# A change to a kernel

A Trainium2 kernel in raw Bass. Each change is traced through the code before it is run; then its result is given, and at the end why.

## The inputs

From the reference program:

~~~python
D_MODEL = 1024
BATCH = 1
SEQ = 512
DEPTH = 1
MEM_LEN = 256
POOL_WINDOWS = (2, 4, 8, 16)
POOL_GROUPS = 4
POOL_GROUP_DIM = D_MODEL // 8
POOL_DIM = POOL_GROUPS * POOL_GROUP_DIM
MLA_HEADS = 8
QK_NOPE_DIM = 128
QK_ROPE_DIM = 64
V_HEAD_DIM = 128
Q_LORA_RANK = 384
KV_LORA_RANK = 256
MLA_V_DIM = MLA_HEADS * V_HEAD_DIM
ROPE_THETA = 10000.0
Q_BLOCK = 128
XATTN_HEADS = 4
XATTN_HEAD_DIM = 128
XATTN_DIM = XATTN_HEADS * XATTN_HEAD_DIM
N_BRANCHES = 3
IN_SPLIT_SIZES = (POOL_DIM, Q_LORA_RANK, KV_LORA_RANK, QK_ROPE_DIM, XATTN_DIM, N_BRANCHES * D_MODEL)
D_IN = sum(IN_SPLIT_SIZES)
N_GROUPS = 4
EXPERTS_PER_GROUP = 8
N_EXPERTS = N_GROUPS * EXPERTS_PER_GROUP
TOP_K = 2
D_EXPERT = D_MODEL // 4
MOE_BLOCK = 128
RMS_EPS = 1e-6
NEG_INF = -1e30
DEPTH_2 = 2
HEAD_DIM = 64
A_Q_HEADS = 8
A_KV_HEADS = 2
WINDOW = 128
B_HEADS = 8
WIN_ROWS = 8
WIN_COLS = 16
QCOLS = 16
KCOLS = QCOLS + WIN_COLS
C_Q_HEADS = 8
C_KV_HEADS = 2
A_Q = A_Q_HEADS * HEAD_DIM
BRANCH_WIDTH = A_Q
def setup_inputs(seed=0):
    out = dict(first_inputs(seed))
    for name, value in second_inputs(seed + 1).items():
        if name != "x":
            out[name + "_2"] = value
    return out
def setup_inputs(seed=0):
    import zlib
    import numpy as np
    out = dict(_drawn_inputs(seed))
    spreads = {}
    factors = {'gate_b': 3.481,
     'q_norm_g': 3.494,
     'mem_norm_g': 3.924,
     'b_router_group': 5.914,
     'b_router_expert': 4.364,
     'ffn1_norm_2': 4.73,
     'mix_norm_2': 8.0,
     'sink_a_2': 8.0,
     'rpb_b_2': 6.037,
     'qnorm_c_2': 8.0,
     'knorm_c_2': 8.0,
     'ffn2_norm_2': 4.974,
     'final_norm_2': 2.728}
    for name, (base, spread) in spreads.items():
        noise = np.random.default_rng([zlib.crc32(name.encode()), seed]).standard_normal(out[name].shape)
        drawn = base * np.exp(spread * noise) if base else spread * noise
        out[name] = __import__('jax').numpy.asarray(drawn.astype(out[name].dtype))
    for name, factor in factors.items():
        out[name] = (out[name] * factor).astype(out[name].dtype)
    return out
~~~

## The kernel

This version passes the check below. Parts that the changes do not touch are left out, as marked.

~~~python
import math
from contextlib import ExitStack, contextmanager
import numpy as np
import concourse.bass as bass
from concourse import mybir
F32 = mybir.dt.float32
F32R = mybir.dt.float32r
I32 = mybir.dt.int32
ALU = mybir.AluOpType
ACT = mybir.ActivationFunctionType
AX = mybir.AxisListType
P = 128
# ... lines 13 to 20 left out
N_ACC = 4
# ... lines 22 to 24 left out
WIN_COLS = 16
# ... lines 26 to 65 left out
class Tally:
# ... lines 67 to 70 left out
    def now(self, name):
        value = self.n.get(name, 0)
        for register, per in self.open:
            if per.get(name, 0):
                value = register * per[name] + value
        return value
    def next(self, name, k=1):
        self.n[name] = self.n.get(name, 0) + k
        return self.now(name)
    def half(self, name, plus):
        value = (self.n.get(name, 0) + plus) // 2
# ... lines 82 to 84 left out
    def acc(self, b=None):
        if b is None:
# ... lines 87 to 89 left out
    def loop(self, eng, times, first=0, **per):
        per = {(("acc", int(k[3:])) if k.startswith("acc") else k): v for k, v in per.items()}
        assert per["panel"] % 2 == 0, "a loop's body takes panels from both slots alike"
        before = dict(self.n)
# ... lines 94 to 98 left out
        did_all = {k: self.n.get(k, 0) - before.get(k, 0) for k in set(self.n) | set(before)}
        wrong = {k: did for k, did in did_all.items() if did not in (0, per.get(k, 0))}
        assert not wrong, f"the body of a loop counts {wrong}"
        for k, did in did_all.items():
            if did:
                self.n[k] = before.get(k, 0) + did * times
# ... lines 105 to 116 left out
PAIRED_LOOP = dict(panel=6, acc0=4, acc1=2, acc2=4, acc3=4, q=2, raw=2, tab0=2, tab1=2, p_max=20, p_scores=20,
                   p_turned=20, p_exp=20, p_copied=10, p_inverse=10, p_spread=4, parts=4)
# ... lines 119 to 121 left out
CLOSING_LOOP = dict(panel=6, acc0=4, acc1=2, acc2=2, acc3=4, q=2, raw=2, tab0=2, tab1=2, p_max=16, p_scores=16,
                    p_turned=16, p_exp=16, p_copied=8, p_inverse=8, p_spread=2, parts=2)
# ... lines 124 to 155 left out
def build(nc, mem, x, meta, positions, tables, g1, g2, tab, w8, w11, wexp, y, rows_in, rows_out):
# ... lines 157 to 161 left out
    with ctx:
        X = sb("X", [P, DC, L])
        at = nc.sbuf_base
        h_hi = sb("h_hi", [P, DC, L], F32R)
        e_h_hi = nc.alloc_sbuf_tensor_at("e_h_hi", [P, 2 * W_COLS], F32, offset=at)
        at = nc.sbuf_base
        h_lo = sb("h_lo", [P, DC, L], F32R)
        e_h_lo = nc.alloc_sbuf_tensor_at("e_h_lo", [P, 2 * W_COLS], F32, offset=at)
        at = nc.sbuf_base
        hid_hi = sb("hid_hi", [P, HID, L], F32R)
        e_hid_hi = nc.alloc_sbuf_tensor_at("e_hid_hi", [P, PARTS * W_COLS], F32, offset=at)
        at = nc.sbuf_base
# ... lines 174 to 177 left out
        at = nc.sbuf_base
        w_hi = sb("w_hi", [P, 2, WIDE * P], F32R)
        e_w_hi = nc.alloc_sbuf_tensor_at("e_w_hi", [P, W_COLS], F32, offset=at)
        at = nc.sbuf_base
# ... lines 182 to 203 left out
        ps = ctx.enter_context(nc.psum_tensor("ps", [P, 2 * N_ACC, BANK], F32))
# ... lines 205 to 229 left out
        hi_done = sem("hi_done")
        lo_done = sem("lo_done")
        acc_full = [sem(f"acc_full{i}") for i in range(N_ACC)]
# ... lines 233 to 269 left out
        e_in = [[sem(f"e_in{i}_{j}") for j in range(2 * PARTS)] for i in range(2)]
# ... lines 271 to 299 left out
        def grouped_pairs(kind, meta=True):
            windowed = kind == "a"
            pairs = []
            for j in range(4):
                for i in range(4):
# ... lines 305 to 307 left out
                    pairs.append(Pair(
# ... lines 309 to 312 left out
                        lambda h, bank, i=i: ps[rows_of_head(h), bank, P * i:P * (i + 1)],
# ... lines 314 to 318 left out
            last = 1 if windowed else 4
            n = P * last
            pairs.append(Pair(
                4 * META, lambda h: aux_flat[rows_of_head(h), META_QUERIES:META_QUERIES + P],
                [(lambda h, lo=META + P * k, hi=META + min(P * (k + 2), n): kb[rows_of_head(h), 0, lo:hi], P * k)
                 for k in range(0, last, 2)] + [(lambda h: kb[rows_of_head(h), 0, 0:META], n)],
                n + META, list(range(last)) + [META_TILE], lambda h, at: ps[rows_of_head(h), 2 * ACC_T + 1, at:at + 4 * META],
# ... lines 326 to 330 left out
        def blocked_pairs(meta=True):
            pairs = []
            for b in range(4):
                cols = slice(BLOCK_FROM[b], BLOCK_FROM[b] + KEY_COLS)
                table = lambda h, b=b: aux[:, h, TABLE_COLS * BLOCK_TYPE[b]:TABLE_COLS * (BLOCK_TYPE[b] + 1)]
                pairs.append(Pair(
# ... lines 337 to 340 left out
                    lambda h, bank, b=b: in_blocks(ps[rows_of_head(h), bank, :])[:, :, WIN_COLS * b:WIN_COLS * (b + 1)],
# ... lines 342 to 380 left out
            steps = []
            for half in range(2):
                for i in range(4):
                    n = P * (i + 1)
                    tok = slice(P * i, n)
                    steps.append(Step(
                        P, [(qb[:, half, tok], kb[:, half, 0:n], 0), (qb[:, 2 + half, tok], kr[:, 0:n], 0)], 0, n,
                        [P * j for j in range(i + 1)],
                        [(P * i, 0, P, [vb[:, half, j, :] for j in range(i + 1)], True, True)],
                        192 ** -0.5, "mask", masks[:, SEQ - n:SEQ], opens=i == 0, closes=i == 3, to=half))
            return steps
        def mem_steps():
            steps = []
            for hd in range(2):
                for i in range(4):
                    steps.append(Step(
                        P, [(qb[:, hd, P * i:P * (i + 1)], kb[:, hd, 0:MEM], 0)], 0, MEM, [0, P],
                        [(P * i, 0, P, [vb[:, hd, j, :] for j in range(2)], True, True)],
                        128 ** -0.5, opens=i == 0, closes=i == 3, to=hd))
            return steps
        def out_chunk(kind, base, s):
            where = {"mla": base * 2 + s.to, "mem": base * 2 + (MEM_O + s.to)}[kind]
            return slice(None), bass.ds(where, 1), slice(0, SEQ)
        def stretch(tile, at, n=E_COLS):
            dims = tile[:, :, :] if len(tile.shape) == 3 else tile[:, :, :, :]
            flat_ = dims.rearrange("p a b -> p (a b)") if len(tile.shape) == 3 else dims.rearrange("p a b c -> p (a b c)")
            return flat_[:, at:at + n]
        ident_r = stretch(hid_hi, PARTS * W_COLS, P)
        e_w = [[[tile[:, W_COLS * i:W_COLS * (i + 1)] for i in range(PARTS)] for tile in (e_hid_hi, e_hid_lo)],
               [[stretch(merged, 0, W_COLS), stretch(merged, W_COLS, W_COLS), e_h_hi[:, 0:W_COLS]],
                [e_h_lo[:, 0:W_COLS], e_h_lo[:, W_COLS:2 * W_COLS], e_h_hi[:, W_COLS:2 * W_COLS]]]]
        o_w = [e_w_hi[:, 0:W_COLS], e_w_lo[:, 0:W_COLS]]
        x_rows = [stretch(qb, 0), stretch(qb, E_COLS)]
        y_rows = [stretch(kb, 0), stretch(vb, 0)]
        h_rows = x_rows + y_rows
        x_cols = [stretch(aux, 0), p_all[:, 0:E_COLS], s_all[:, 0:E_COLS]]
        picked = [[stretch(merged, E_COLS * i) for i in range(4)], x_rows + x_cols[0:2]]
        indices = flat(cs[:, :, :]).bitcast(I32)
        row_index, weight_index = indices[:, 0:2 * STEPS], indices[:, 2 * STEPS:2 * STEPS + PARTS * OVERFLOW]
        at_column = stretch(aux, 0).rearrange("p (a c) -> p a c", a=8)
        past = p_all[:, 512:512 + 8 * (STEPS + 1)].rearrange("p (a n) -> p a n", a=8)
        in_step = p_all[:, 768:768 + 8 * STEPS].rearrange("p (a n) -> p a n", a=8)
        at_step = p_all[:, 1024:1024 + 16 * STEPS].rearrange("p (a n) -> p a n", a=8)
        e_act = [t32[:, i, 0:2 * P] for i in range(2)]
        a_cols = [t32[:, 2, 2 * P * i:2 * P * (i + 1)] for i in range(2)]
        o_act, o_cols = (t32[:, i, 2 * P:4 * P] for i in range(2))
        def place(n):
            return 3 * (n // 2) + 2 * (n % 2)
        def o_place(m):
            return 3 * m + 1
        def out_place(n):
            return place(n) - (n == BASE_STEPS - 1)
        def o_out_place(m):
            return o_place(m) + (m == OVERFLOW // 2 - 1)
        def e_used(n, i):
            return (up_used, 2 * n + i + 1) if i < 2 else (down_used, out_place(n) + 1)
        token_root = s_all[:, 440:444]
        logits_turned = p_all[0:N_GROUPS + EXPERTS, 0:SEQ]
        last_root = qb[:, 3, 0:SEQ]
        joint_sum = qb[:, 2, 0:SEQ]
        joint_gain, joint_weight = s_all[:, 448:448 + DC], sinks[:, 0:DC]
        def last_squares(c):
            return merged[:, c, :] if c else kb[:, 0, :]
        def squares_of(c):
            return s_sb[:, 2 * (c % 2), 0:L]
        block = ctx.enter_context(nc.Block())
        @block.tensor
        def _(pe):
            T = Tally()
            def halves(n):
                return [(0, 0, HALF), (1, HALF, HALF)] if n == L else [(0, 0, n)]
            def panel():
                slot = T.n.get("panel", 0) % 2
                pe.wait_ge(lo_done, T.next("panel") + 2)
                return slot
            def take(b=None):
                b, k = T.acc(b)
                pe.wait_ge(acc_free[b], k)
                return b
            def w(slot, j, n=P):
# ... lines 461 to 466 stand in the diff
                    if ready is not None:
                        pe.wait_ge(ready[0], ready[1] + k + 1)
                    for i, (u, v) in enumerate(((wh, ah), (wh, al), (wl, ah))):
                        for bank, at, m in halves(n):
                            ins = pe.matmul(ps[:, 2 * b + bank, 0:m], u, v[:, at:at + m],
                                            start=(k == 0 and i == 0), stop=(k == last and i == 2))
                ins.then_inc(acc_full[b], 1)
            def turn_values(vT, tiles, b=None):
                pe.wait_ge(raw_q, T.next("raw"))
                b = take(b)
                for t, (at, _) in enumerate(tiles):
                    ins = pe.transpose(ps[:, 2 * b + t // 4, P * (t % 4):P * (t % 4 + 1)], vT[:, at:at + P], ident)
                ins.then_inc(acc_full[b], 1)
            def h(k, n, at=0):
                return pair(h_hi, h_lo, k, n, at)
            def h_all(n, at=0):
                return [h(k, n, at) for k in range(DC)]
            def norm_sum(n, src=None):
                pe.wait_ge(sums_ready, T.next("sums"))
                b = take()
                src = merged[:, 0, :] if src is None else src
                for bank, at, m in halves(n):
                    ins = pe.matmul(ps[:, 2 * b + bank, 0:m], ones, src[:, at:at + m], start=True, stop=True)
                ins.then_inc(acc_full[b], 1)
            def small(lhs, rhs, n, b=None):
                pe.wait_ge(raw_q, T.next("raw"))
                b = take(b)
                for bank, at, m in halves(n):
# ... lines 495 to 500 stand in the diff
                pe.wait_ge(q_ready, T.next("q"))
                def scores(t):
                    s, b = steps[t], take(t % 2)
                    out = acc_flat(b)
                    last_of = {col: i for i, (_, _, col) in enumerate(s.scores)}
                    seen = set()
                    for i, (lhs, rhs, col) in enumerate(s.scores):
                        ins = pe.matmul(out[0:s.M, col:col + rhs.shape[-1]], lhs, rhs,
                                        start=col not in seen, stop=last_of[col] == i)
                        seen.add(col)
                    ins.then_inc(acc_full[b], 1)
                def turn(t):
                    s = steps[t]
                    pe.wait_ge(probs_ready, T.next("probs"))
                    take(ACC_T)
                    out = acc_flat(ACC_T)
                    for m, col in enumerate(s.turns):
                        ins = pe.transpose(out[:, P * m:P * (m + 1)], s_sb[:, t % (AHEAD + 1), col:col + P], ident)
                    ins.then_inc(acc_full[ACC_T], 1)
                def sum_values(t):
                    s = steps[t]
                    pe.wait_ge(acc_free[ACC_T], turned[t] + 1)
                    if s.opens:
                        take(ACC_O)
                    out = acc_flat(ACC_O)
                    for col, row, n, tiles, starts, stops in s.values:
                        for m, v in enumerate(tiles):
                            ins = pe.matmul(out[:, col:col + n], v, pT[:, t % 2, m, row:row + n],
                                            start=starts and m == 0, stop=stops and m == len(tiles) - 1)
                    if s.closes:
                        ins.then_inc(acc_full[ACC_O], 1)
                turned = {}
                for t in range(AHEAD):
                    scores(t)
                for t in range(len(steps)):
                    if t + AHEAD < len(steps):
                        scores(t + AHEAD)
                    turn(t)
                    turned[t] = T.now(("acc", ACC_T))
                    if t:
                        sum_values(t - 1)
                sum_values(len(steps) - 1)
            def paired_attention(pairs, shape, begun=None):
                scored, turned, exped = T.now("p_max"), T.now("p_turned"), T.now("p_exp")
                copied, inverted = T.now("p_copied"), T.now("p_inverse")
                for b in (0, 1, ACC_T):
                    pe.wait_ge(acc_free[b], T.now(("acc", b)) + 1)
                def scores(t):
                    s = pairs[t]
                    if shape.wide and t:
                        pe.wait_ge(p_max, scored + 2 * t)
                    elif t > 1:
                        pe.wait_ge(p_max, scored + 2 * (t - 1))
                    for k, (keys, col) in enumerate(s.keys):
                        for h in range(2):
                            rhs = keys(h)
                            n = rhs.shape[-1] if len(rhs.shape) == 2 else rhs.shape[-1] * rhs.shape[-2]
                            ins = pe.matmul(scores_of(shape, t, h)[:, col:col + n], s.query(h), rhs,
                                            start=True, stop=True)
                            if k == len(s.keys) - 1:
                                ins.then_inc(p_scores, 1)
                def turn(t, h):
                    s = pairs[t]
                    pe.wait_ge(p_exp, exped + 2 * t + h + 1)
                    if shape.wide and h:
                        pe.wait_ge(p_copied[0], copied + t + 1)
                    elif t:
                        pe.wait_ge(p_copied[1 if shape.wide else h], copied + t)
                    for m in range(len(s.tiles)):
                        ins = pe.transpose(turned_of(shape, h)[:, P * m:P * (m + 1)],
                                           slot_of(shape, t, h)[:, P * m:P * (m + 1)], ident)
                    ins.then_inc(p_turned, 1)
                def values(t):
                    s = pairs[t]
                    for h in range(2):
                        pe.wait_ge(p_copied[h], copied + t + 1)
                    if s.to == "meta":
                        take(ACC_T)
                        result, spread_to = 2 * P, 3 * P
                    else:
                        if s.opens:
                            take(ACC_O)
                        result, spread_to = 2 * ACC_O, 2 * ACC_O + 1
                    last = len(s.tiles) - 1
                    for m, tile in enumerate(s.tiles):
                        for h in range(2):
                            pe.matmul(s.out(h, result), vb_flat[:, P * tile + 64 * h:P * tile + 64 * h + 64],
                                      p_tiles(shape, t, h)[:, P * m:P * m + s.M], start=m == 0, stop=m == last)
# ... lines 589 to 592 left out
                    if s.closes:
                        ins.then_inc(acc_full[ACC_T if s.to == "meta" else ACC_O], 1)
                scores(0)
                if begun is not None:
                    begun()
                for t in range(len(pairs)):
                    if t + 1 < len(pairs):
                        if begun is not None and pairs[t + 1].late:
                            pe.wait_ge(q_ready, T.now("q") + 1)
                        scores(t + 1)
                    if begun is not None and t == 0:
# ... lines 604 to 613 left out
                T.next("parts", sum(s.closes for s in pairs))
                if begun is not None:
                    T.next("q")
            def merge(n, o_at, deep, written=None, at=0):
                chunks = 2 * BRANCH_CHUNKS if deep else BRANCH_CHUNKS
                acts = [pair(hid_hi, hid_lo, o_at + k, n, at) for k in range(chunks)]
                written = written or (acc_free[ACC_O], T.now(("acc", ACC_O)) + 1)
                with T.loop(pe, 2, **(MERGE8 if deep else MERGE4)):
                    for two in range(2):
                        if deep:
                            for one in range(2):
                                linear(n, h_all(n))
                                pe.wait_ge(*written)
                                linear(n, acts)
                        else:
# ... lines 629 to 631 left out
                            slot = panel()
                            for one in range(2):
                                product(take(), n, [w(slot, 4 * one + k) for k in range(4)], acts)
            def out_proj(n):
                ready = (merged_ready, T.now("merged"))
                T.next("merged", DC)
                for d in range(DC):
                    ready = ready if d == 0 else None
                    linear(n, [pair(hid_hi, hid_lo, k, n) for k in range(DC)], ready)
# ... lines 641 to 644 left out
            for first, n, of in ((0, SEQ, x_squares), (DC, MEM, mem_squares)):
                b = take()
# ... lines 647 to 649 left out
                ins.then_inc(acc_full[b], 1)
# ... lines 651 to 676 left out
            with T.loop(pe, MLA_PAIRS, **MLA_LOOP):
                slot = panel()
                product(take(), SEQ, [w(slot, k) for k in range(3)], cq)
                slot = panel()
                for half in range(2):
                    product(take(), SEQ, [w(slot, 3 * half + k) for k in range(3)], cq)
                small(table("rot64"), t32[:, 2, 0:SEQ], SEQ)
                for one in range(2):
                    slot = panel()
                    for half in range(2):
                        product(take(), SEQ, [w(slot, 2 * half + k) for k in range(2)], ckv)
# ... lines 688 to 696 left out
            slot = panel()
            for g in range(4):
                b = take()
                product(b, SEQ, [w(slot, g)], [pair(hid_hi, hid_lo, O4 + g, SEQ)])
# ... lines 701 to 703 left out
            ready = normed()
            slot = panel()
            b = take()
            n = N_GROUPS + EXPERTS
            for k in range(DC):
                pe.wait_ge(ready[0], ready[1] + (k + 1))
                wh, wl = w(slot, k, n)
                ah, al = h(k, SEQ)
                for i, (u, v) in enumerate(((wh, ah), (wh, al), (wl, ah))):
                    ins = pe.matmul(ps[0:n, 2 * b, :], u, v, start=(k == 0 and i == 0), stop=(k == DC - 1 and i == 2))
            ins.then_inc(acc_full[b], 1)
            pe.wait_ge(sums_ready, T.next("sums"))
            b_sums = take()
            for u in range(4):
                ins = pe.matmul(ps[:, 2 * b_sums, u:u + 1], merged[:, 0, P * u:P * (u + 1)], ones[:, 0:1], start=True, stop=True)
            ins.then_inc(acc_full[b_sums], 1)
            pe.wait_ge(acc_free[b], T.n[("acc", b)] + 1)
            b = take()
            for t in range(4):
                ins = pe.transpose(ps[:, 2 * b, n * t:n * (t + 1)], logits_turned[:, P * t:P * (t + 1)], ident[0:n, 0:n])
            ins.then_inc(acc_full[b], 1)
            pe.wait_ge(ident_ready, 1)
            for t in range(4):
                take(t)
# ... lines 728 to 731 left out
                ins.then_inc(acc_full[t], 1)
            pe.wait_ge(counts_ready, 1)
            pe.wait_ge(route_in, 16)
            b = take()
# ... lines 736 to 742 left out
            ins.then_inc(acc_full[b], 1)
            pe.wait_ge(counts_ready, 2)
            b = take()
            for a in range(8):
                ins = pe.matmul(ps[:, 2 * b, 0:2 * STEPS], at_column[:, a, :], at_step[:, a, :], start=a == 0, stop=a == 7)
            ins.then_inc(acc_full[b], 1)
# ... lines 749 to 755 left out
            def up_half(to, i, x_at, weights):
                for k in range(4 * i, 4 * i + 4):
                    cols = slice(BANK * (k % 4), BANK * (k % 4 + 1))
                    for e in range(2):
                        ins = pe.matmul(ps[CAP * e:CAP * (e + 1), to, :], x_at[:, P * k + CAP * e:P * k + CAP * (e + 1)],
                                        weights[e][:, cols], start=k == 0, stop=k == DC - 1)
                return ins
            def down_rows(a_at, weights):
                for f in range(2):
                    for half in range(2):
                        for e in range(2):
                            at = E_COLS * f + BANK * half
                            ins = pe.matmul(ps[CAP * e:CAP * (e + 1), 4 + half, :], a_at[:, P * f + CAP * e:P * f + CAP * (e + 1)],
                                            weights[e][:, at:at + BANK], start=f == 0, stop=f == 1)
# ... lines 770 to 843 left out
            for b in range(N_ACC):
                take(b)
            for t in range(4):
                pe.wait_ge(summed, t + 1)
                for c in range(DC):
                    ins = pe.transpose(ps[:, c, P * t:P * (t + 1)], picked[0][t][:, P * c:P * (c + 1)], ident)
                    if t == 3 and c % 2:
                        ins.then_inc(acc_full[c // 2], 1)
            b = take()
# ... lines 853 to 860 left out
            ins.then_inc(acc_full[b], 1)
            pe.wait_ge(joint_ready, 1)
            b = take()
            pe.matmul(ps[:, 2 * b, :], ones, joint_sum, start=True, stop=True).then_inc(acc_full[b], 1)
            def ffn(n=L):
                ready = normed()
                for g in range(GROUPS):
# ... lines 868 to 873 left out
                    linear(n, h_all(n), ready if g == 0 else None)
# ... lines 875 to 883 left out
                    def down(ready=None):
                        linear(n, [pair(hid_hi, hid_lo, k, n) for k in range(UNITS)], ready)
# ... lines 886 to 890 left out
            def mixer(n, at):
                meta = n == L
                ready = normed()
                tiles = token_tiles(True)
                for kind in "abc":
                    rot = table("rot64")
                    if kind == "b":
                        with T.loop(pe, 2, **(PAIRED_LOOP if meta else CLOSING_LOOP)):
                            for c in range(2):
# ... lines 900 to 902 left out
                                b = take()
# ... lines 904 to 906 left out
                                ins.then_inc(acc_full[b], 1)
                                b = take(0)
                                pe.transpose(ps[:, 2 * b, 0:P], t32[:, 0, 0:P], ident).then_inc(acc_full[b], 1)
# ... lines 910 to 912 left out
                    else:
                        def head_sums():
                            pe.wait_ge(squares, T.next("squares"))
                            b = take()
                            for bank, at, m in halves(L):
                                ins = pe.matmul(ps[:, 2 * b + bank, 0:m], pairs, squares_of(0)[:, at:at + m],
                                                start=True, stop=True)
                            ins.then_inc(acc_full[b], 1)
                        def query_sums(j):
                            pe.wait_ge(squares, T.next("squares"))
                            b = take()
# ... lines 924 to 930 left out
                            ins.then_inc(acc_full[b], 1)
                        linear(L, h_all(L), ready if kind == "a" else None)
# ... lines 933 to 951 left out
                    merge(n, O4, False, (parts_ready, T.now("parts")), at)
# ... lines 953 to 964 left out
        def _(act):
            T = Tally()
            def split(m, count, width=PANEL):
                slot = m % 2
                act.wait_ge(raw_in[slot], 16 * count + 16)
                act.activation(w_hi[:, slot, 0:width * P], raw[:, slot, 0:width * P], ACT.Copy).then_inc(hi_done, 1)
            def full(b=None):
                b, k = T.acc(b)
                act.wait_ge(acc_full[b], k)
# ... lines 974 to 981 left out
            def norm(n, n_squares=0, src=None, of=D, to_h=False, to=None):
# ... lines 983 to 987 left out
                root(b, as_acc(t32[:, 1, 0:n], n) if to is None else to, n, of)
# ... lines 989 to 992 left out
            def attention(steps, kind, base=0):
                def exps(t):
# ... lines 995 to 999 left out
                    out = s_sb[0:s.M, at, s.lo:s.hi + (s.sink is not None)]
# ... lines 1001 to 1026 left out
            def paired_attention(pairs, shape):
                base, turned = T.now("p_max"), T.now("p_turned")
                def exp(t, h):
# ... lines 1030 to 1032 left out
                    out = slot_of(shape, t, h)[0:s.M, 0:s.n + (s.sink is not None)]
# ... lines 1034 to 1061 left out
            def merge(n, deep, branch=None):
                with T.loop(act, 2, **(MERGE8 if deep else MERGE4)) as i:
                    def gate(d, use):
# ... lines 1065 to 1067 left out
                        if branch is None:
# ... lines 1069 to 1085 left out
            def several(n, then=PANEL):
                for _ in range(n):
# ... lines 1088 to 1126 left out
            with T.loop(act, MLA_PAIRS, **MLA_LOOP) as g:
# ... lines 1128 to 1131 left out
                for _ in range(2):
                    full()
                    last_of_panel()
                for _ in range(2):
# ... lines 1136 to 1322 left out
        def _(ve):
            T = Tally()
            def full(b=None):
                b, k = T.acc(b)
                ve.wait_ge(acc_full[b], k)
# ... lines 1328 to 1361 left out
            def norm_of_summed(n, src, gain, write, layer=None):
                ve.drain().then_inc(sums_ready, 1)
                if layer is not None:
                    ve.wait_ge(layer_in, layer)
                norm_tail(n, src, gain, DC, write)
            def sum_squares(total, tmp, parts):
                ve.tensor_tensor(total, parts[0], parts[0], ALU.mult)
                for part in parts[1:]:
# ... lines 1370 to 1403 left out
            def meta_values(b, bank):
                return ve.tensor_copy(vb_flat[0:META, P * META_TILE:P * (META_TILE + 1)], ps[0:META, 2 * b + bank, 0:P])
# ... lines 1406 to 1415 left out
            def turn_sum(v, tmp, n, outs, cos=None, at=0):
                ve.tensor_tensor(v, v, cs[:, 0, at:at + n] if cos is None else cos, ALU.mult)
# ... lines 1418 to 1420 left out
            low, high = slice(0, 64), slice(64, 128)
# ... lines 1422 to 1468 left out
            def paired_attention(pairs, shape, where, begun=None, later=None):
                scored, turned, exped, kept = T.now("p_scores"), T.now("p_turned"), T.now("p_exp"), T.now("p_spread")
                def first(t, h):
# ... lines 1472 to 1484 left out
                    if s.sink is not None:
# ... lines 1486 to 1520 left out
                if begun is not None:
                    begun()
                for t in range(len(pairs)):
# ... lines 1524 to 1532 left out
                    if later is not None and t == 1:
# ... lines 1534 to 1541 left out
                last = len(pairs) - 1
                if pairs[last - 1].closes:
                    finish(last - 1)
                    settle()
                weigh_out(last)
                finish(last)
# ... lines 1548 to 1597 left out
            def route():
# ... lines 1599 to 1670 left out
                for slot, one in enumerate((one_1, one_2)):
                    for j in range(N_GROUPS):
                        at = picks[:, per * EXPERTS * slot:per * EXPERTS * (slot + 1)]\
# ... lines 1674 to 1852 left out
            with T.loop(ve, MLA_PAIRS, **MLA_LOOP) as g:
# ... lines 1854 to 1856 left out
                rotated(t32[:, 2, 0:SEQ], s_sb[:, 1, 0:SEQ], SEQ,
                       [(low, qb[low, 2, 0:SEQ]), (high, qb[high, 3, 0:SEQ])])
# ... lines 1859 to 2195 left out
        def _(pool):
            T = Tally()
            pool.sem_inc(lo_done, 2)
            for tile in (e_w_hi, e_w_lo):
                pool.memset(tile[:, PANEL * P:WIDE * P], 0.0)
            def low_part(width):
                m = T.n.get("panel", 0)
                slot = m % 2
                pool.wait_ge(hi_done, T.next("panel"))
                cols = slice(0, width * P)
                pool.tensor_tensor(w_lo[:, slot, cols], raw[:, slot, cols], w_hi[:, slot, cols].bitcast(F32),
                                   ALU.subtract).then_inc(lo_done, 1)
# ... lines 2208 to 2273 left out
        def _(sp):
# ... lines 2275 to 2280 left out
            def load(width):
                m = T.n.get("panel", 0)
                sp.wait_ge(lo_done, T.next("panel"))
# ... lines 2284 to 2321 left out
            for t in range(4):
                for slot in range(2):
                    at = SEQ * slot + P * t
                    sp.dma_start(picked[slot][t], rows_out[at:at + P, :]).then_inc(picked_in[t], 16)
# ... lines 2326 to 2345 left out
    at = 0
# ... lines 2347 to 2352 left out
def constant_tables():
    t = np.zeros((P, N_COLUMNS), np.float32)
    def put(name, a):
        at, n = COLUMNS[name]
# ... lines 2357 to 2377 left out
    slot, tile = np.arange(8)[None, :] // 4, np.arange(8)[None, :] % 4
    put("ids", np.concatenate([SEQ * slot + P * tile + p[:, None], P * tile + p[:, None]], axis=1) - NONE)
# ... lines 2380 to 2382 left out
    after = np.where(p[None, :] <= p[:, None], 0, NEG)
    put("causal", np.concatenate([np.zeros((P, SEQ - P)), after], axis=1))
    before = np.where(p[None, :] >= p[:, None], 0, NEG)
# ... lines 2386 to 2400 left out
def weight_stream(a):
# ... lines 2402 to 2455 left out
    for l in range(LAYERS):
# ... lines 2457 to 2463 left out
        at = {"a": 0, "b": 768, "c": 2304}
        gates = 3072
        for n, kind in enumerate("abc"):
# ... lines 2467 to 2492 left out
def laid_out(a):
# ... lines 2494 to 2500 left out
    for b in (0, 1, 3):
        row, col, key_row, key_col = (v.reshape([-1 if i == at else 1 for at in range(4)]) for i, v in enumerate((
# ... lines 2503 to 2506 left out
        at = np.where(seen, (2 * WIN_COLS - 1) * (key_row - row + 7) + off, 15 * (2 * WIN_COLS - 1))
        at = np.broadcast_to(at, (8, WIN_COLS, 8, KEY_COLS)).reshape(P, BLOCK_KEYS)
# ... lines 2509 to 2544 left out
~~~

## The check

Each version is built for the chip and then run in the instruction-level simulator with its race detector on. The run must end, and the outputs must be finite and agree with the reference within bounds. A version can fail by a data race, a semaphore race, a deadlock, NaN or inf, wrong values, a read of memory that it has not written, or a refusal by the build. The simulator fills memory that was never written with NaN and refuses most reads of bytes that still belong to an earlier tile.

## Change 1, to the kernel above

~~~diff
--- before.py
+++ after.py
@@ -461,6 +461,17 @@
                 return w_hi[:, slot, j * n:(j + 1) * n], w_lo[:, slot, j * n:(j + 1) * n]
             def pair(hi, lo, j, n, at=0):
                 return hi[:, j, at:at + n], lo[:, j, at:at + n]
+            def high_then_low(b, n, weights, acts, low):
+                last = len(weights) - 1
+                for k, ((wh, _), parts) in enumerate(zip(weights, acts)):
+                    for i, v in enumerate(parts):
+                        for bank, at, m in halves(n):
+                            pe.matmul(ps[:, 2 * b + bank, 0:m], wh, v[:, at:at + m], start=(k == 0 and i == 0), stop=False)
+                pe.wait_ge(lo_done, low)
+                for k, ((_, wl), (ah, _)) in enumerate(zip(weights, acts)):
+                    for bank, at, m in halves(n):
+                        ins = pe.matmul(ps[:, 2 * b + bank, 0:m], wl, ah[:, at:at + m], start=False, stop=k == last)
+                ins.then_inc(acc_full[b], 1)
             def product(b, n, weights, acts, ready=None):
                 last = len(weights) - 1
                 for k, ((wh, wl), (ah, al)) in enumerate(zip(weights, acts)):
@@ -495,6 +506,12 @@
                     ins = pe.matmul(ps[:, 2 * b + bank, 0:m], lhs, rhs[:, at:at + m], start=True, stop=True)
                 ins.then_inc(acc_full[b], 1)
             def linear(n, acts, ready=None):
+                if ready is None:
+                    slot = T.n.get("panel", 0) % 2
+                    panel_of = T.next("panel") + 2
+                    pe.wait_ge(hi_done, panel_of)
+                    high_then_low(take(), n, [w(slot, k) for k in range(len(acts))], acts, panel_of)
+                    return
                 slot = panel()
                 product(take(), n, [w(slot, k) for k in range(len(acts))], acts, ready)
             def attention(steps):
~~~

### Trace

1. The diff, in order.
 - Hunk 1 adds `high_then_low(b, n, weights, acts, low)` on the tensor queue. It reads `w_hi`, the activation pairs and `w_lo`, writes banks `2*b + bank` of `ps`, waits on `lo_done` in its middle, and increments `acc_full[b]` by 1.
 - Hunk 2 changes `linear`. With `ready is None` it takes the slot and panel count by itself, waits on `hi_done` at `panel_of`, takes an accumulator, and calls `high_then_low`. With `ready` given, the old path through `panel()` and `product` stays.
 - No buffer, shape, pool tag or semaphore is new. `hi_done` gains a second waiter.

2. Arithmetic of the new accumulation. `product` issues, per k, `(wh, ah), (wh, al), (wl, ah)`. The new helper issues wh·ah and wh·al for every k, then wl·ah for every k. Take 8 chunks and n = SEQ = 512: `halves` gives one half if n is not L, so 16 matmuls precede the wait and 8 follow. The set of 24 products is the same; only the fp32 summation order differs. Closed as far as values go.

3. Flags of the group. Question: does a bank lose its partial sum? `start=(k == 0 and i == 0)` holds once per bank, on the first matmul there; for n = L the two halves go to banks 2b and 2b+1, each with its own start. The Trainium skill's page on PSUM says that the first matmul clears the bits of its whole bank and that later ones without the flag add. Every later matmul has `start=False`, and `stop=k == last` lands on the last low product of each bank. The accumulator b is held from `take()` until `acc_full[b]`, and only the low products intervene. Closed.

4. Operands. `wh` and `wl` are the slices `w` returns, `v` and `ah` the F32R activation slices as in `product`. Nothing new in dtype or memory. The final `ins` is the last low matmul; matmuls complete in program order, so one increment covers the group. Closed.

5. What `lo_done` counts. The GpSimd block begins with `pool.sem_inc(lo_done, 2)`, and each `low_part` ends in `.then_inc(lo_done, 1)`. After the low part of panel m (m = 1, 2, 3, ...) its value is m + 2. `panel()` waits `T.next("panel") + 2`: panel 1 needs 3, panel 2 needs 4, panel 50 needs 52. The loader's `sp.wait_ge(lo_done, T.next("panel"))` uses the same offset: panels 1 and 2 load at once against the 2, panel 3 needs 3, meaning that panel 1's raw slot has been consumed. In the new helper `low` is `panel_of` = m + 2, which is right for `lo_done`.

6. What `hi_done` counts. `split` ends with `act.activation(w_hi[...], ..., ACT.Copy).then_inc(hi_done, 1)`, one per panel. Question: does it also start at 2? No printed line adds a preset, and the other waiter settles it: `low_part` does `pool.wait_ge(hi_done, T.next("panel"))` with no offset, and then reads `w_hi[:, slot, cols]`. For panel 1 that is `hi_done >= 1`. If `hi_done` began at 2, this wait would pass before the first split and the pool would read unwritten `w_hi`, so the passing code would fail. Hence `hi_done` is m after the split of panel m.

7. The new wait with numbers. `panel_of = T.next("panel") + 2`, then `pe.wait_ge(hi_done, panel_of)`. For panel m it demands `hi_done >= m + 2`. With m = 10: the wait is for 12, while the split of panel 10 brings the count to 10. It therefore asks for the split of panel 12, two panels ahead, in the slot of panel 10 itself. The offset that belongs to the preset of `lo_done` is applied to a semaphore that has none. In a loop the value is register times per plus the same offset, so middle and last trips carry the same excess of 2.

8. Can the split of panel m + 2 run before the PE does panel m? `split` waits only for `raw_in[slot]`, then overwrites `w_hi[:, slot]`. The raw load of panel 12 needs `lo_done >= 12`, which the low part of panel 10 gives without the PE, so that gate opens. What protects panel 10's high part from being overwritten must then be the Activation program itself, since `split` carries no wait on the PE. The printed part of its MLA loop shows how: `full()` and then `last_of_panel()`, with `full` doing `act.wait_ge(acc_full[b], k)`. The body of `last_of_panel` is left out, but in a passing kernel the refill of a slot has to come after the accumulator of the panel read from that slot, or the PE's reads of `w_hi` would race.

9. The cycle follows. PE at panel 10 waits for `hi_done >= 12`; ACT increments to 12 only after `full()` sees the accumulator of panel 10; that accumulator is signalled by `ins.then_inc(acc_full[b], 1)` at the end of `high_then_low`, which lies behind the PE wait. The PE queue is in order, so nothing later can pass the wait. Other engines then run dry: the pool has at most the low part of panel 11 to do, the loader at most panels 12 and 13.

10. Could the alternative hold, with ACT ahead by two splits? Then panel 12 would already lie in `w_hi` slot 0 where panel 10 is to be read, and the old `product` would have been wrong. That branch contradicts the passing version, so the wait is not met.

11. Is this path reached? `merge` with `deep` calls `linear(n, h_all(n))` with no `ready`; `out_proj` passes None for d from 1 to 7; the mixer passes None for kinds other than "a"; `ffn` passes None for g > 0. So at the latest the first deep merge or `out_proj` d = 1 blocks. The calls with `ready` run as before.

12. Remaining place: had the threshold been met, the early high reads would be ordered by the ACT increment and the low ones by `lo_done`, so no race arises there. The forecast: PE stalls for ever at the first `linear` without `ready`, on every schedule, before any wrong value can be read. The kernel is expected to hang.

Verdict before the run: it deadlocks (chance of passing: 3 in 100).

### Result

The version deadlocked.

~~~text
DeadlockException: Deadlock detected!
simulate(): machine quiescent with 7 timeline(s) still parked — deadlock:
  Core 0: PE waits for ACT, ACT waits for PE.
  The program has branches, so an instruction said to be still to come may never run.
  Core 0: PE is stuck at I-25994 (FusedRegOps, just before kernel.py:469): hi_done (Sem111) is 4 and must be >= 5. ACT I-16328 (Activation, kernel.py:987) adds 1 on each pass of its loop, and ACT is stuck in that loop at I-26050; 265 more instructions would add to it.
  Core 0: ACT is stuck at I-26050 (FusedRegOps, just before kernel.py:987): acc_full2 (Sem115) is 0 and must be >= 1. PE I-205 (Matmult, kernel.py:473) would add 1, but comes 24 instructions after I-25994, where PE is stuck; 102 more instructions would add to it.
  Core 0: DVE is stuck at I-19772 (TensorTensor, kernel.py:1406): acc_full2 (Sem115) is 0 and must be >= 1. PE I-205 (Matmult, kernel.py:473) would add 1, but comes 24 instructions after I-25994, where PE is stuck; 102 more instructions would add to it.
  Core 0: PL is stuck at I-24801 (TensorTensor, kernel.py:2223): hi_done (Sem111) is 4 and must be >= 5. ACT I-16328 (Activation, kernel.py:987) adds 1 on each pass of its loop, and ACT is stuck in that loop at I-26050; 265 more instructions would add to it.
  Core 0: SP is stuck at I-26316 (FusedRegOps, just before kernel.py:2305): lo_done (Sem112) is 6 and must be >= 7. PL I-24801 (TensorTensor, kernel.py:2223) adds 1 on each pass of its loop, and PL is stuck in that loop at I-24801; 23 more instructions would add to it.
~~~

## Trying a fix

Step 7 found it: `panel_of` carries the `+ 2` preset of `lo_done` into the `hi_done` wait. The message's PE value 5 is panel 3 plus 2; `hi_done` is 4, so split 3 is done. The repair must wait for the bare panel count and keep the offset for `lo_done`.

~~~diff
--- before.py
+++ after.py
@@ -509,7 +509,7 @@
                 if ready is None:
                     slot = T.n.get("panel", 0) % 2
-                    panel_of = T.next("panel") + 2
+                    panel_of = T.next("panel")
                     pe.wait_ge(hi_done, panel_of)
-                    high_then_low(take(), n, [w(slot, k) for k in range(len(acts))], acts, panel_of)
+                    high_then_low(take(), n, [w(slot, k) for k in range(len(acts))], acts, panel_of + 2)
                     return
                 slot = panel()
~~~

Panel 3 now needs `hi_done >= 3`, which the count of 4 meets, and the low products still need `lo_done >= 5`. ACT and GpSimd each increment in order, so later increments do no harm. The remaining risk is an activation operand whose readiness came only through the earlier `lo_done` wait in a left-out part; the explicit `written` wait and `take()` make that unlikely. Chance of passing: 88 in 100.

The patched version passed the check.

The pass confirms that the two thresholds together end the deadlock without a race or a wrong value; the patched version was not run on a chip. The patch cures the fault and gives up nothing of the change: high products still start before the low part is awaited. The `written` wait that the forecast leans on stands only in `merge`, and its remark on left-out parts was a guess. The printed lines show no second place to mend.

## Why change 1 failed

The deciding rule, that a threshold must use its own semaphore's starting count, comes from the code. Before the change the PE waited on `lo_done` alone, in `panel()`; the low part follows the split, so that wait covered `w_hi` too. A chip would hang as well: the waits are in the program, and the Trainium skill's page on debugging hangs names unsatisfiable semaphore waits as a cause.

The trace in hindsight. The forecast was right, and by the right cause: step 7, with step 9 closing the cycle.

Some details are false. Step 10 says "in `w_hi` slot 0 where panel 10 is to be read": `T.n` is 9 before `next`, so 9 % 2 gives slot 1. Step 5 says the loader "uses the same offset": its wait is m with no added 2, although the values listed there are right. Step 12's aside that no race would arise "had the threshold been met" fits a threshold of m, the one the patched version uses; at m + 2, the one that the change wrote, the split of panel m + 2 would already have overwritten the slot, as step 10 says, so the high reads would be ordered but would read the wrong panel's values.

Step 8 rested on the left-out body of `last_of_panel`. The first result settles that doubt: ACT stopped one split ahead of the PE's panel, waiting for the accumulator. Step 9's reach also fits: the pool finished panel 4, and SP, waiting for 7, had passed the waits of panels 5 and 6.

To carry over. When a change makes an engine wait on an earlier semaphore of a chain, recount the threshold from that semaphore's own start and increments, and check that the engine making the increment can reach it without first waiting for a result that lies behind the new wait.
